# A change to a kernel

A Trainium2 kernel in raw Bass. Each change is traced through the code before it is run; then its result is given, and at the end why.

## The inputs

From the reference program:

~~~python
D_MODEL = 1024
BATCH = 1
SEQ = 512
DEPTH = 2
HEAD_DIM = 64
ROPE_THETA = 10000.0
NORM_EPS = 1e-6
D_FF = 4 * D_MODEL
Q_BLOCK = 128
A_HEADS = D_MODEL // (2 * HEAD_DIM)
IDX_HEADS = 4
DSA_TOPK = 256
B_HEADS = D_MODEL // (2 * HEAD_DIM)
B_KV_GROUPS = 2
CMP_BLOCK = 32
CMP_STRIDE = 16
CMP_HIDDEN = 256
SLC_BLOCK = 64
SLC_TOPN = 16
WINDOW = 512
C_HEADS = D_MODEL // (2 * HEAD_DIM)
EVEN_SPLITS = (A_HEADS * HEAD_DIM, HEAD_DIM, HEAD_DIM, IDX_HEADS * HEAD_DIM, HEAD_DIM, IDX_HEADS, B_HEADS * HEAD_DIM, 6 * B_KV_GROUPS * HEAD_DIM, 3 * B_HEADS)
EVEN_IN = sum(EVEN_SPLITS)
EVEN_MIX = (A_HEADS + B_HEADS) * HEAD_DIM
ODD_MIX = C_HEADS * 2 * HEAD_DIM
ODD_IN = 3 * ODD_MIX
DEPTH_2 = 1
GRID_W = 64
N_META = 16
EPS = 1e-6
NA_HEADS = 8
NA_HEAD_DIM = 64
NA_WIDTH = NA_HEADS * NA_HEAD_DIM
NA_WIN_H = 8
NA_WIN_W = 16
HG_HEADS = 4
HG_DK = 128
HG_DV = 128
HG_KDIM = HG_HEADS * HG_DK
HG_VDIM = HG_HEADS * HG_DV
HG_CHUNK = 16
D_FF_2 = 4 * D_MODEL
IN_COLS = sum(IN_SPLIT)
def setup_inputs(seed=0):
    out = dict(first_inputs(seed))
    for name, value in second_inputs(seed + 1).items():
        if name != "x":
            out[name + "_2"] = value
    return out
def setup_inputs(seed=0):
    import zlib
    import numpy as np
    out = dict(_drawn_inputs(seed))
    spreads = {}
    factors = {'even_cmp_pe': 7.324,
     'odd_lambda': 8.0,
     'hg_norm_2': 3.653,
     'na_rpb_2': 8.0,
     'hg_lb_logits_2': 5.391}
    for name, (base, spread) in spreads.items():
        noise = np.random.default_rng([zlib.crc32(name.encode()), seed]).standard_normal(out[name].shape)
        drawn = base * np.exp(spread * noise) if base else spread * noise
        out[name] = jnp.asarray(drawn.astype(out[name].dtype))
    for name, factor in factors.items():
        out[name] = (out[name] * factor).astype(out[name].dtype)
    return out
~~~

## The kernel

This version passes the check below. Parts that the changes do not touch are left out, as marked.

~~~python
import math
from contextlib import ExitStack
import numpy as np
import concourse.bass as bass
from concourse import mybir
F32 = mybir.dt.float32
BF16 = mybir.dt.bfloat16
U8 = mybir.dt.uint8
R32 = mybir.dt.float32r
ALU = mybir.AluOpType
ACT = mybir.ActivationFunctionType
AX = mybir.AxisListType
T = 512
D = 1024
NT = 4
KT = 8
# ... lines 17 to 26 left out
ROW_NAMES = [("mix_norm_g", 16), ("mlp_norm_g", 16), ("norm_mix_2", 8), ("norm_mlp_2", 8),
             ("hg_lb_logits_2", 16), ("even_cmp_pe", 32), ("odd_subln_g", 1), ("hg_norm_2", 4)]
ROW_AT = {}
for _n, _k in ROW_NAMES:
    ROW_AT[_n] = sum(k for _, k in ROW_NAMES[:len(ROW_AT)])
NROWS = sum(k for _, k in ROW_NAMES)
def shape_constants():
# ... lines 34 to 36 left out
    c["c_cos"] = np.tile(np.cos(ang), (4, 1)).astype(np.float32)
    c["c_sin"] = np.tile(np.sin(ang), (4, 1)).astype(np.float32)
    rot = np.zeros((128, 128), np.float32)
    for b in (0, 64):
        for d in range(32):
            rot[b + 32 + d, b + d] = -1.0
            rot[b + d, b + 32 + d] = 1.0
    c["c_rot"] = rot
    c["c_ident"] = np.eye(128, dtype=np.float32)
# ... lines 46 to 67 left out
    def next(self, *names):
        self.n += self.by
        for name in names:
            assert Signal.counting or self.n <= self.values[name], name
            if Signal.counting:
                self.values[name] = self.n
        return self.sem, self.by
    def at(self, name):
        return self.sem, 1 if Signal.counting else self.values[name]
# ... lines 77 to 88 left out
def build(nc, ins, out):
    ctx = ExitStack()
    with ctx:
# ... lines 92 to 98 left out
        banks = ctx.enter_context(nc.psum_tensor("banks", [128, 8, 512], F32))[:, :, :]
        bank = [banks[:, i, :] for i in range(8)]
        h = sb("h", [128, NT, D])
        rows = sb("rows", [NROWS, 128])
        ident = sb("k_c_ident", [128, 128])
# ... lines 104 to 107 left out
        uTh = sb("uTh", [128, KT, T], R32)
        uTl = sb("uTl", [128, KT, T], R32)
        uM = sb("uM", [128, KT, 2 * META], R32)
# ... lines 111 to 114 left out
        ARENA = 17920
# ... lines 116 to 118 left out
        cols = sb("cols", [128, 128])
# ... lines 120 to 130 left out
        cosT = sb("k_c_cos", [128, T])
        sinT = sb("k_c_sin", [128, T])
        rotm = sb("k_c_rot", [128, 128])
# ... lines 134 to 141 left out
        xs = [big[:, ARENA - (i + 1) * D:ARENA - i * D] for i in range(NT)]
# ... lines 143 to 155 left out
        def regions(at, *shapes):
            views = []
            for shape in shapes:
                views.append(region(at, shape))
                at += int(np.prod(shape[1:]))
            return views, at
        def col(name, k):
            return cols[:, ROW_AT[name] + k:ROW_AT[name] + k + 1]
        x_in = [signal(f"x_in{i}", 16) for i in range(NT)]
        ident_in, rows_in, rope_in = signal("ident_in", 16), signal("rows_in", 16), signal("rope_in", 16)
# ... lines 166 to 171 left out
        stored = signal("stored", 16)
        p_mm, p_turn, p_rot = signal("p_mm"), signal("p_turn"), signal("p_rot")
# ... lines 174 to 177 left out
        v_norm, v_up, v_max, v_prob, v_top = [signal(n) for n in ("v_norm", "v_up", "v_max", "v_prob", "v_top")]
        v_misc, v_hg, v_sum, v_go = [signal(n) for n in ("v_misc", "v_hg", "v_sum", "v_go")]
# ... lines 180 to 182 left out
        def wsrc(name, r0, kts, c0, ncols):
            return ins[name][r0:r0 + kts * 128, c0:c0 + ncols].rearrange("(k p) n -> p k n", p=128)
# ... lines 185 to 204 left out
        for g in range(2):
            fm_piece(("in", f"qa{g * 2}"), "even_w_in", g * 256)
            piece(("in", f"qb{g * 2}"), 8, 256, [
                ((lambda v, k=k, s=s: v[:, k, :].rearrange("p (j g d) -> p g j d", g=2, j=2)[:, s]),
                 ins["even_w_in"][k * 128:(k + 1) * 128, 964 + s * 256 + g * 128:964 + s * 256 + (g + 1) * 128]
                 .rearrange("p (j d) -> p j d", j=2)) for s in range(2) for k in range(KT)])
            for c in range(2):
                piece(("w1", c, g), 8, 256, [(whole, ins["even_cmp_w1"][0, c][g * 1024:(g + 1) * 1024, :].rearrange(
                    "(k p) n -> p k n", p=128))], True)
        for c in range(2):
            src = ins["even_w_out"][:, c * 512:(c + 1) * 512]
# ... lines 216 to 222 left out
        for tag, up, down in (("mlp0", "mlp_up_0", "mlp_down_0"), ("mlp1", "mlp_up_1", "mlp_down_1"),
                              ("mlp2", "w_up_2_0", "w_down_2_0")):
            for q in range(4):
                for g in range(4):
                    fm_piece((tag, "up", q, g), up, q * 1024 + g * 256)
                for c in range(2):
                    for g in range(2):
                        rows_q = ins[down][q * 1024:(q + 1) * 1024, c * 512:(c + 1) * 512]
# ... lines 231 to 258 left out
        ORDER, TAKES, SPLITS = [], [], []
# ... lines 260 to 264 left out
        def stage_no(key):
            if to_third(key):
                return 2
            return [k for k in ORDER if not to_third(k)].index(key) % 2
# ... lines 269 to 271 left out
        def halves_of(key):
            kts, ncols, _, _ = SPEC[key]
            b = SPLITS.index(key) % 2
            return WH[b][:, 0:kts * ncols], WL[b][:, 0:kts * ncols]
        def take(pe, key):
            kts, ncols, _, raw = SPEC[key]
            if Signal.counting:
                TAKES.append(key)
                if key[3:4] != ("P",):
                    if key not in ORDER:
                        ORDER.append(key)
                    if key in LOADED_EARLY:
                        ORDER.append(LOADED_EARLY[key])
                elif key[4] == 0:
                    ORDER.extend(key[0:3] + c for c in BLOCKS)
                if not raw:
                    SPLITS.append(key)
# ... lines 289 to 292 left out
            return [x.rearrange("p (k n) -> p k n", n=ncols) for x in halves_of(key)]
        at_split = {}
        def whole_of(key):
            if key[3:4] != ("P",):
                return stage_of(key), piece_in[stage_no(key)].at(key)
            c = SEVEN[key[4]][1]
            if c in ("t1", "t2", "t3", "t4"):
                return (SB if c in ("t2", "t4") else SA), v_sum.at(key[0:3] + (c,))
            return stage_of(key[0:3] + c), piece_in[stage_no(key[0:3] + c)].at(key[0:3] + c)
        def split(e, key, ahead=1):
            last = TAKES.index(key) + ahead
            while at_split[e] <= min(last, len(TAKES) - 1):
                k = TAKES[at_split[e]]
                at_split[e] += 1
                if SPEC[k][3]:
                    continue
                n = SPLITS.index(k)
                hi, lo = halves_of(k)
                source, ready = whole_of(k)
                if e == "act":
                    act = engine[e]
                    act.wait_ge(*ready)
                    if n >= 2:
                        act.wait_ge(*p_mm.at(("free", SPLITS[n - 2])))
                    act.activation(hi, source, ACT.Copy).then_inc(*a_hi.next(k))
                else:
                    dve = engine[e]
                    dve.wait_ge(*a_hi.at(k))
                    dve.tensor_tensor(lo, source, hi.bitcast(F32), ALU.subtract).then_inc(*v_lo.next(k))
        def split_part(e, key, x, parts):
            assert TAKES[at_split[e]] == key
            n = SPLITS.index(key)
            hi, lo = halves_of(key)
            source, ready = whole_of(key)
            s = slice(x * 2048 // parts, (x + 1) * 2048 // parts)
            last = x == parts - 1
            if e == "act":
# ... lines 330 to 336 stand in the diff
                dve.wait_ge(*a_hi.at((key, x)))
                dve.tensor_tensor(lo[:, s], source[:, s], hi[:, s].bitcast(F32), ALU.subtract).then_inc(
                    *v_lo.next((key, x), *([key] if last else [])))
            if last:
                at_split[e] += 1
        engine = {}
        def wait_used(sp, key):
            if SPEC[key][3]:
                sp.wait_ge(*p_mm.at(("free", key)))
            elif is_block(key):
                q = key[0:3]
                if key[3:] == (0, 0):
                    sp.wait_ge(*v_lo.at(q + ("P", 0)))
                    sp.wait_ge(*v_sum.at(q + ("t1",)))
                elif key[3:] == (0, 1):
                    sp.wait_ge(*v_lo.at(q + ("P", 4)))
                    sp.wait_ge(*v_sum.at(q + ("t4",)))
                else:
                    if key[3:] == (1, 1):
                        sp.wait_ge(*v_lo.at(q + ("P", 3)))
                    sp.wait_ge(*v_sum.at(q + ("t3",)))
            else:
                sp.wait_ge(*v_lo.at(key))
        def load_piece(sp, n):
            key = ORDER[n]
            kts, ncols, parts, _ = SPEC[key]
            before = [k for k in ORDER[:n] if stage_no(k) == stage_no(key)]
            if before:
                wait_used(sp, before[-1])
            if key == ("w1", 0, 0):
                sp.wait_ge(*p_turn.at(("n0", KT - 1)))
            elif stage_no(key) == 2 and key[0] != "w1" and key[2] == 0:
                sp.wait_ge(*p_turn.at(({"mlp0": "n1", "mlp1": "n3", "mlp2": "n5"}[key[0]], 1, 7)))
            v = stage_of(key).rearrange("p (k n) -> p k n", n=ncols)
            for dst, src in parts:
                sp.dma_start(dst(v), src).then_inc(*piece_in[stage_no(key)].next(key))
        def products(pe, outp, pairs, start, stop):
            n = len(pairs)
            for k, (lh, ll, rh, rl) in enumerate(pairs):
                for m, (x, y) in enumerate(((lh, rh), (lh, rl), (ll, rh))):
                    t = pe.matmul(outp, x, y, start=(start and k == 0 and m == 0), stop=(stop and k == n - 1 and m == 2))
            return t
        def tokens(k, t0, n):
            if t0 == T:
                return uMh[:, k, 0:n], uMl[:, k, 0:n]
            return uTh[:, k, t0:t0 + n], uTl[:, k, t0:t0 + n]
        def fm(pe, outp, w, c0, tag, n0=0, n=T):
            wh, wl = w
            for k in range(KT):
                if tag is not None:
                    pe.wait_ge(*v_part.at((tag, k)))
                t = products(pe, outp, [(wh[:, k, c0:c0 + 128], wl[:, k, c0:c0 + 128], *tokens(k, n0, n))],
                             k == 0, k == KT - 1)
            return t
        def fm_meta(pe, outp, w, c0, ks=range(KT)):
            wh, wl = w
            for k in ks:
                pe.matmul(outp[:, 0:2 * META], wh[:, k, c0:c0 + 128], uM[:, k, :], start=(k == 0), stop=False)
                t = pe.matmul(outp[:, 0:META], wl[:, k, c0:c0 + 128], uMh[:, k, :], start=False, stop=(k == KT - 1))
            return t
        def tm(pe, outp, w, t0, part, ncols, k0):
            wh, wl = w
# ... lines 399 to 412 stand in the diff
                act.wait_ge(*x_in[i].at("x"))
                if i >= 2:
                    act.wait_ge(*a_sq.now(1))
                act.activation(Q[i % 2], h[:, i, :], ACT.Square, accum_out=nrm[:, i, 0:1]).then_inc(*a_sq.next(("n0", i)))
            yield
        def act_norm(act):
            act.wait_ge(*v_misc.at("cols"))
            for k in range(KT):
                act.wait_ge(*p_turn.at(("n0", k)))
                act.activation(uTh[:, k, 0:T], bank[k], ACT.Copy, scale=col("mix_norm_g", k)).then_inc(*a_part.next(("n0", k)))
            yield
        def dve_norm(dve):
            for i in range(NT):
# ... lines 426 to 433 stand in the diff
                                         in1=uTh[:, k, 0:T].bitcast(F32), op0=ALU.mult, op1=ALU.subtract).then_inc(
                    *v_part.next(("n0", k)))
            yield
        def pool_norm(pool, tag, twice=False):
            for i in range(NT):
                pool.wait_ge(*v_norm.at((tag, "ms", i)))
                pool.tensor_tensor(nrm[:, i, 5:6], nrm[:, i, 4:5], half[:, 0:1], ALU.pow).then_inc(*g_pow.next((tag, i)))
                if twice:
                    pool.wait_ge(*v_norm.at((tag, "ms2", i)))
                    pool.tensor_tensor(nrm[:, i, 8:9], nrm[:, i, 7:8], half[:, 0:1], ALU.pow).then_inc(
                        *g_pow.next((tag, "2", i)))
            yield
        def pe_add(pe, tag, lhs, nk, ready, free, banks=range(8), cs=range(2)):
            for c in cs:
                for g in range(nk // 4):
                    key = tag + (c, g)
                    wh, wl = take(pe, key)
                    ready(pe, g)
                    for i in range(NT):
                        if g == 0:
                            free(pe, c, i)
                        t = products(pe, bank[banks[c * 4 + i]], [(*lhs(g * 4 + k, i), wh[:, k, :], wl[:, k, :]) for k in range(4)],
                                     g == 0, g == nk // 4 - 1)
                        names = [(tag, c, i)] if g == nk // 4 - 1 else []
                        if i == NT - 1:
                            names.append(("free", key))
                        if names:
                            t.then_inc(*p_mm.next(*names))
                        yield
        def act_add(act, tag, nk):
            for c in range(2):
                for g in range(nk // 4):
                    split("act", tag + (c, g))
                    yield
        def dve_add(dve, tag, nk, banks=range(8)):
            for c in range(2):
                for g in range(nk // 4):
# ... lines 471 to 476 left out
        def pe_add_norm(pe, tag, lhs, ready, free, norm, banks, half=None):
# ... lines 478 to 496 left out
        def pe_turned(pe, norm, i):
            ph, j = divmod(i, 2)
            pe.wait_ge(*v_norm.at((norm, "x", i)))
            if i == 2:
                pe.wait_ge(*v_part.at((norm, 0, KT - 1)))
            for k in (0, 4, 1, 5, 2, 6, 3, 7):
                t = pe.transpose(norm_rows(norm, ph, k)[:, j * 128:(j + 1) * 128], xn[i][:, k * 128:(k + 1) * 128], ident)
                if j and k >= 4:
                    t.then_inc(*p_turn.next((norm, ph, k)))
        def act_parts(act, norm, ph):
            _, gname, g0 = NORMS[norm]
            s = slice(ph * 256, ph * 256 + 256)
            for k in range(KT):
                if k < 4:
                    act.wait_ge(*p_turn.at((norm, ph, k + 4)))
# ... lines 512 to 515 left out
        def dve_parts(dve, norm, ph):
            _, gname, g0 = NORMS[norm]
            s = slice(ph * 256, ph * 256 + 256)
            for k in range(KT):
# ... lines 520 to 552 left out
        def dve_add_norm(dve, tag, norm, banks):
# ... lines 554 to 564 left out
            def mean(i):
                dve.wait_ge(*a_sq.at((tag, 1, i)))
                dve.tensor_tensor(nrm[:, i, 0:1], nrm[:, i, 0:1], nrm[:, i, 1:2], ALU.add).then_inc(*v_norm.next((norm, i)))
                dve.wait_ge(*v_norm.now())
                dve.tensor_scalar(nrm[:, i, 4:5], nrm[:, i, 0:1], 1.0 / D, EPS, ALU.mult, ALU.add).then_inc(
                    *v_norm.next((norm, "ms", i)))
                if gain:
                    dve.wait_ge(*a_sq.at((tag, 1, i, "gain")))
                    dve.tensor_tensor(nrm[:, i, 2:3], nrm[:, i, 2:3], nrm[:, i, 3:4], ALU.add).then_inc(*v_norm.next((norm, "g", i)))
                    dve.wait_ge(*v_norm.now())
                    dve.wait_ge(*g_pow.at((norm, i)))
                    dve.tensor_scalar(nrm[:, i, 6:7], nrm[:, i, 2:3], nrm[:, i, 5:6], nrm[:, i, 5:6], ALU.mult,
                                      ALU.mult).then_inc(*v_norm.next((norm, "sq", i)))
                    dve.wait_ge(*v_norm.now())
                    dve.tensor_scalar(nrm[:, i, 7:8], nrm[:, i, 6:7], 1.0 / D, EPS, ALU.mult, ALU.add).then_inc(
                        *v_norm.next((norm, "ms2", i)))
            def scaled(i):
                dve.wait_ge(*g_pow.at((norm, "2", i) if gain else (norm, i)))
                if gain:
                    dve.tensor_scalar(xn[i], xn[i], nrm[:, i, 5:6], nrm[:, i, 8:9], ALU.mult, ALU.mult).then_inc(
                        *v_norm.next((norm, "x", i)))
                elif norm == "final":
                    dve.scalar_tensor_tensor(out=h[:, i, :], in0=h[:, i, :], scalar=nrm[:, i, 5:6], in1=fgain,
                                             op0=ALU.mult, op1=ALU.mult).then_inc(*v_norm.next((norm, "x", i)))
                else:
                    dve.tensor_scalar(xn[i], h[:, i, :], nrm[:, i, 5:6], None, ALU.mult).then_inc(*v_norm.next((norm, "x", i)))
# ... lines 591 to 595 left out
            if norm == "final":
                dve.wait_ge(*gain_in.at("final"))
# ... lines 598 to 615 left out
            if gain:
                for i in range(NT):
                    dve.scalar_tensor_tensor(out=h[:, i, :], in0=h[:, i, :], scalar=nrm[:, i, 5:6], in1=fgain,
                                             op0=ALU.mult, op1=ALU.mult).then_inc(*v_norm.next((norm, "h", i)))
            yield
        def pe_first(pe, norm, w, banks):
            for ph in range(2):
# ... lines 623 to 625 left out
                for f in range(2):
                    for k in range(KT):
                        pe.wait_ge(*v_part.at((norm, ph, k)))
                        t = products(pe, bank[banks[f]][:, ph * 256:ph * 256 + 256],
                                     [(w[0][:, k, f * 128:(f + 1) * 128], w[1][:, k, f * 128:(f + 1) * 128],
                                       *tokens(k, ph * 256, 256))], k == 0, k == KT - 1)
# ... lines 632 to 883 left out
        def pe_rope(pe, r, hook=None):
            w = None
            for n in range(len(r.units) + 2):
                if n >= 2:
# ... lines 888 to 893 left out
                    else:
                        pe.wait_ge(*rope_in.at("rot"))
                    pe.matmul(bank[3 + m % 2], rotm, r.buf(m), start=True, stop=True).then_inc(*p_rot.next(r.units[m][0]))
# ... lines 897 to 924 left out
        def pool_rope(pool, r):
            for n in range(len(r.units)):
# ... lines 927 to 932 left out
                else:
                    pool.wait_ge(*rope_in.at("rot"))
                pool.tensor_tensor(TT[2 * n % 4][:, 0:T], r.buf(n), cosT, ALU.mult).then_inc(*g_cos.next(name))
                yield
        def dve_rope(dve, r, hook=None):
            for n in range(len(r.units) + 2):
                if n >= 2:
# ... lines 940 to 946 left out
                    else:
                        dve.wait_ge(*rope_in.at("rot"))
                    dve.tensor_tensor(TT[(2 * m + 1) % 4][:, 0:T], bank[3 + m % 2], sinT, ALU.mult).then_inc(
                        *v_rope.next((name, "sin")))
# ... lines 951 to 961 left out
        (qaT, kaT, va, qiT, kiT, qbT, kcT, ksT, vsb, kwT, vcT, vw), at = regions(
            0, [128, 4, T], [128, T], [128, 4, 64], [128, 2, T], [128, T], [128, 4, T], [128, T], [128, T],
            [128, 4, 128], [128, T], [128, T], [128, 4, 128])
# ... lines 965 to 971 left out
        pe_cols = cols[:, ROW_AT["even_cmp_pe"]:ROW_AT["even_cmp_pe"] + 32]
        r_index = Rope("n0", [("ki", ("in", "ki"), 0, kiT, 1.0), ("qi0", ("in", "ki"), 1, qiT[:, 0, :], 1.0),
# ... lines 974 to 1065 left out
        def pe_kc(pe):
# ... lines 1067 to 1071 left out
            pe.matmul(bank[3], rotm, r_kc.buf(0), start=True, stop=True).then_inc(*p_rot.next("kc"))
# ... lines 1073 to 1081 left out
        def dve_kc(dve):
            split("dve", ("in", "kc"))
            dve.wait_ge(*p_rot.at("kc"))
            dve.tensor_tensor(TT[1][:, 0:T], bank[3], sinT, ALU.mult).then_inc(*v_rope.next(("kc", "sin")))
# ... lines 1086 to 1092 left out
        def pool_kc(pool):
            pool.wait_ge(*a_rope.at("kc"))
            pool.wait_ge(*v_rope.at("ka"))
            pool.tensor_tensor(TT[0][:, 0:T], r_kc.buf(0), cosT, ALU.mult).then_inc(*g_cos.next("kc"))
# ... lines 1097 to 1108 left out
        def dve_blocks(dve, c):
            dve.wait_ge(*shifted_in[c].at("X"))
            if c == 0:
                dve.wait_ge(*a_sq.at(("n0", 3)))
# ... lines 1113 to 1123 left out
        def pool_blocks(pool):
            pool.wait_ge(*g_misc.at("lev"))
            pool.dma_start(w2s, ins["even_cmp_w2"].rearrange("o c (f p) d -> p (o c f) d", p=128)).then_inc(*w2_in.next("w2"))
# ... lines 1127 to 1322 left out
        def pe_flip(pe, n):
            b, p = turned(n), PX[n % 4]
            pe.wait_ge(*v_prob.at(("even", n)))
            pe.wait_ge(*(a_flip.at(("even", n - 1)) if n else v_rope.at((ER[0][0], "sin"))))
            for g in range(2):
                for k in range(width(n) // 128):
                    s = slice(k * 128, (k + 1) * 128)
                    t = pe.transpose(b[:, g, s], p[:, g, s], ident)
# ... lines 1331 to 1392 left out
        def pe_er(pe, m, x):
            name, key, part, _ = ER[m]
            if x == 2:
# ... lines 1396 to 1398 left out
                pe.matmul(er_turned(m), rotm, er_buf(m), start=True, stop=True).then_inc(*p_rot.next(name))
                return
            if x == 0:
# ... lines 1402 to 1405 left out
                elif m:
                    pe.wait_ge(*v_rope.at((ER[m - 1][0], "sin")))
# ... lines 1408 to 1420 left out
        def pool_er(pool, m):
# ... lines 1422 to 1424 left out
            pool.tensor_tensor(TT[2 * m % 4][:, 0:T], er_buf(m), cosT, ALU.mult).then_inc(*g_cos.next(name))
        def dve_er(dve, m):
# ... lines 1427 to 1429 left out
            dve.tensor_tensor(TT[(2 * m + 1) % 4][:, 0:T], er_turned(m), sinT, ALU.mult).then_inc(*v_rope.next((name, "sin")))
# ... lines 1431 to 1434 left out
        def split_er(name, n):
            for n0, key in ER_SPLITS.items():
                if n0 <= n < n0 + 4:
                    split_part(name, key, n - n0, 4)
# ... lines 1439 to 1581 left out
        meta_gain = cols[:, ROW_AT["norm_mix_2"]:ROW_AT["norm_mix_2"] + KT].unsqueeze(2).to_broadcast([128, KT, META])
        meta_y = Q[1][:, 0:KT * META].rearrange("p (k n) -> p k n", n=META)
        def pool_meta(pool):
            pool.wait_ge(*a_sq.at((("mlp0", "down", 3), 1, 3)))
            pool.dma_start(Q[0][0:META, :], ins["meta_tokens_2"]).then_inc(*meta_in.next("meta"))
            yield
            pool.wait_ge(*v_norm.at(("meta", "ms")))
# ... lines 1589 to 1596 left out
        def dve_meta(dve):
            dve.wait_ge(*a_sq.at("meta"))
            dve.tensor_scalar(nrm[0:META, 0, 10:11], nrm[0:META, 0, 11:12], 1.0 / D, EPS, ALU.mult, ALU.add).then_inc(
                *v_norm.next(("meta", "ms")))
            dve.wait_ge(*g_pow.at("meta"))
            dve.tensor_scalar(Q[0][0:META, :], Q[0][0:META, :], nrm[0:META, 0, 9:10], None, ALU.mult).then_inc(
                *v_norm.next(("meta", "x")))
            yield
        def pe_meta_columns(pe):
            pe.wait_ge(*v_norm.at(("meta", "x")))
            pe.wait_ge(*values_taken(3))
            for k in range(KT):
                t = pe.transpose(bank[3][:, k * META:(k + 1) * META], Q[0][0:META, k * 128:(k + 1) * 128],
                                 ident[0:META, 0:META])
            t.then_inc(*p_turn.next("meta"))
            yield
        def dve_meta_columns(dve):
            dve.wait_ge(*p_turn.at("meta"))
            dve.tensor_tensor(meta_y, bank[3][:, 0:KT * META].rearrange("p (k n) -> p k n", n=META), meta_gain,
# ... lines 1616 to 1625 left out
        def pool_lambda(pool):
            pool.wait_ge(*p_turn.at(("n2", 1, 7)))
            pool.dma_start(lamb, bass.AP(ins["odd_lambda"].tensor, 0, [[0, 128], [1, 256]])).then_inc(*lambda_in.next("l"))
# ... lines 1629 to 1653 left out
        def pe_dr(pe):
            for m in range(len(DR) + 1):
# ... lines 1656 to 1663 left out
                for hf in range(2):
# ... lines 1665 to 1670 left out
                    if hf == 0 and m:
# ... lines 1672 to 1675 left out
                        else:
                            pe.wait_ge(*v_rope.at((DR[m - 2][0], "sin")))
                        pe.matmul(bank[7], rotm, dr_buf(m - 1), start=True, stop=True).then_inc(*p_rot.next(before))
# ... lines 1679 to 1696 left out
        def pool_dr(pool):
            for m in range(len(DR) + 1):
                if m:
# ... lines 1700 to 1703 left out
                    pool.tensor_tensor(TT[2 * (m - 1) % 4][:, 0:T], dr_buf(m - 1), cosT, ALU.mult).then_inc(*g_cos.next(name))
                yield
                yield
        def dve_dr(dve):
            for m in range(len(DR) + 1):
# ... lines 1709 to 1711 left out
                if m:
# ... lines 1713 to 1716 left out
                    dve.tensor_tensor(TT[(2 * m - 1) % 4][:, 0:T], bank[7], sinT, ALU.mult).then_inc(
                        *v_rope.next((name, "sin")))
# ... lines 1719 to 1777 left out
        def pe_diff_flip(pe, n):
# ... lines 1779 to 1781 left out
            for k in range(i + 1):
                t = pe.transpose(bank[3][:, k * 128:(k + 1) * 128], diff_p(n, 0)[:, k * 128:(k + 1) * 128], ident)
# ... lines 1784 to 1791 left out
        def pe_diff_out(pe, n):
# ... lines 1793 to 1797 left out
            if i == 0 and hh >= 2:
                pe.wait_ge(*v_part.at(("rows", hh - 2)))
# ... lines 1800 to 1812 left out
        def act_rows_square(act, hh):
            act.wait_ge(*p_out.at(("diff", hh * 4 + 3)))
            if hh >= 2:
                act.wait_ge(*v_norm.at(("rows", hh - 2, "ms")))
            elif hh == 1:
                act.wait_ge(*v_part.at("meta"))
            act.activation(Q[hh % 2][:, 0:T], head_bank(hh), ACT.Square).then_inc(*a_sq.next(("rows", hh)))
        def dve_rows_total(dve, hh):
            ss, r = row_norm(hh)
            dve.wait_ge(*a_sq.at(("rows", hh)))
            dve.tensor_reduce(ss, by_rows(Q[hh % 2][:, 0:T]), AX.X, ALU.add).then_inc(*v_norm.next(("rows", hh, "ss")))
            dve.wait_ge(*v_norm.now())
            dve.tensor_scalar(ss, ss, 1.0 / 128, EPS, ALU.mult, ALU.add).then_inc(*v_norm.next(("rows", hh, "ms")))
        def pool_rows_total(pool, hh):
            ss, r = row_norm(hh)
            pool.wait_ge(*v_norm.at(("rows", hh, "ms")))
            pool.tensor_tensor(r, ss, half[:, 0:4], ALU.pow).then_inc(*g_pow.next(("rows", hh)))
        def dve_rows_scale(dve, hh):
            ss, r = row_norm(hh)
            dve.wait_ge(*g_pow.at(("rows", hh)))
            if hh >= 2:
                dve.wait_ge(*p_flip.at(("rows", hh - 2)))
            dve.tensor_tensor(by_rows(OQ[:, hh % 2, :]), by_rows(head_bank(hh)), r.unsqueeze(2).to_broadcast([128, 4, 128]),
                              ALU.mult).then_inc(*v_norm.next(("rows", hh)))
        def pe_rows_turn(pe, hh):
            pe.wait_ge(*v_norm.at(("rows", hh)))
            for i in range(NT):
                s = slice(i * 128, (i + 1) * 128)
                t = pe.transpose(head_bank(hh)[:, s], OQ[:, hh % 2, s], ident)
            t.then_inc(*p_flip.next(("rows", hh)))
        def act_rows_turn(act, hh):
            act.wait_ge(*p_flip.at(("rows", hh)))
            act.wait_ge(*v_misc.at("subg"))
            act.activation(oTh[:, hh, :], head_bank(hh), ACT.Copy, scale=subg).then_inc(*a_part.next(("rows", hh)))
        def dve_rows_rest(dve, hh):
            dve.wait_ge(*a_part.at(("rows", hh)))
            dve.scalar_tensor_tensor(out=oTl[:, hh, :], in0=head_bank(hh), scalar=subg, in1=oTh[:, hh, :].bitcast(F32),
                                     op0=ALU.mult, op1=ALU.subtract).then_inc(*v_part.next(("rows", hh)))
# ... lines 1851 to 1925 left out
        def pe_out1_half(pe):
# ... lines 1927 to 1932 left out
            pe.wait_ge(*v_part.at(("rows", 3)))
            for i in range(NT):
                if i == 0:
                    pe.wait_ge(*a_rope.at("dq7"))
                elif i == 1:
                    pe.wait_ge(*v_rope.at(("dq7", "sin")))
# ... lines 1939 to 1946 left out
            pe.wait_ge(*v_part.at(("rows", 6)))
# ... lines 1948 to 1950 left out
            pe.wait_ge(*v_part.at(("rows", 7)))
# ... lines 1952 to 1957 left out
        def pe_out1(pe):
            def ready(pe, g):
                pe.wait_ge(*v_part.at(("rows", 7)))
            def free(pe, c, i):
                pe.wait_ge(*v_part.at(("rows", 7)))
            return pe_add_norm(pe, ("out1",), out1_rows, ready, free, "n3", BANKS["out1"], pe_out1_half(pe))
        (nq, nk, nv, nbr), at = regions(0, [128, 4, T], [128, 4, T + 2 * META], [128, 4, T], [128, 2, 896])
# ... lines 1965 to 2070 left out
        def pool_pad(pool):
            pool.wait_ge(*p_turn.at(("n4", 1, 7)))
            pool.dma_start(winm, ins["c_win"]).then_inc(*win_in.next("win"))
            pool.dma_start(pad.rearrange("h a b -> (h a) b"), ins["c_zero"]).then_inc(*zero_in.next("zero"))
            pool.wait_ge(*zero_in.at("zero"))
            pool.dma_start(pad[:, :, 48:79], ins["na_rpb_2"].rearrange("o h a b -> (o h) a b")).then_inc(*pad_in.next("pad"))
            pool.wait_ge(*pad_in.at("pad"))
            yield
        def pool_bias(pool, hh):
# ... lines 2080 to 2082 left out
            elif hh == 2:
                pool.wait_ge(*v_norm.at(("n4", 3)))
# ... lines 2085 to 2201 left out
        def pe_na_flip(pe, n):
# ... lines 2203 to 2210 left out
            for g in range(2):
                for k in range(4):
                    s = slice(k * 128, (k + 1) * 128)
                    pe.transpose(bank[3 + g][:, s], q[:, g, s], ident)
            if n + 1 < len(NA):
                pe.wait_ge(*v_max.at(("na", n + 1, "s")))
            for g in range(2):
                t = pe.transpose(NA_META_T[:, g * 128:(g + 1) * 128], q[:, g, T:T + META], ident)
# ... lines 2219 to 2304 left out
        lg = cols[:, ROW_AT["hg_lb_logits_2"]:ROW_AT["hg_lb_logits_2"] + 16].rearrange("p (a l k) -> p a l k", a=2, l=2)
        def gate_part(hd, x, d):
            return region(HG0 + hd % 2 * GSET + GATE_AT[x, d], [128, T if x == "Q" else W])
        def crossed(hd, x, d, m, n, at=0):
# ... lines 2309 to 2370 left out
        for hd in range(4):
            row = slots_of(BESIDE[hd])
            for li in range(7):
# ... lines 2374 to 2376 left out
                if hd and li in (0, 1, 2, 4):
                    SLOTS.append(({0: "keys", 1: "state", 2: "o", 4: "turn"}[li], hd - 1))
                SLOTS += share[1:]
        row = slots_of(BEHIND)
        SLOTS += row[:2] + [("keys", 3)] + row[2:5] + [("state", 3)] + row[5:8] + [("o", 3)] + row[8:14] + [("turn", 3)] + row[14:]
# ... lines 2382 to 2408 left out
        def pe_fill(pe, job, c):
# ... lines 2410 to 2432 left out
            else:
                wh, wl = fill_w[job[0]]
                per = KT // parts_of(job)
# ... lines 2436 to 2496 left out
        def dve_diag(dve, hd):
            dve.wait_ge(*p_hg.at(("diag", hd)))
            dve.tensor_tensor(chunks(AT(hd)), chunks(fill_bank(("diag", hd))), ident.unsqueeze(1).to_broadcast([128, 4, 128]),
# ... lines 2500 to 2580 left out
        def pe_keys(pe, hd):
            for d in range(2):
# ... lines 2583 to 2585 left out
                for c in range(4):
                    t = pe.transpose(b[:, c * 128:(c + 1) * 128], gate_part(hd, "K", d)[:, c * 128:(c + 1) * 128], ident)
                t.then_inc(*p_hg.next((hd, "kh", d)))
            pe_rest_free(pe, hd, "km")
            pe.transpose(rest_bank(hd, "km")[0:META, 0:128], gate_part(hd, "K", 0)[:, T:W], ident).then_inc(*p_hg.next((hd, "km")))
# ... lines 2591 to 2677 left out
        def pe_turn(pe, hd):
            pe_rest_free(pe, hd, "oh")
            pe.wait_ge(*v_hg.at((hd, "oh")))
            for c in range(4):
                t = pe.transpose(rest_bank(hd, "oh")[:, c * 128:(c + 1) * 128], oh[:, c, :], ident)
# ... lines 2683 to 2686 left out
        MIXED = [region(HG0 + 2 * GSET, [128, T]), region(NVM_AT, [128, T]), P[2][:, 0:T], cosT, sinT, selF, Q[1][:, T:2 * T],
# ... lines 2688 to 2716 left out
        def pe_slots(pe):
            for t in range(len(SLOTS)):
# ... lines 2719 to 2723 left out
                else:
                    {"keys": pe_keys, "state": pe_state, "o": pe_o, "turn": pe_turn}[s[0]](pe, s[1])
# ... lines 2726 to 2748 left out
        def dve_slots(dve):
            for t in range(len(SLOTS) + 5):
# ... lines 2751 to 2753 left out
                if s[0] == "turn":
# ... lines 2755 to 2768 left out
                    dve_normed(dve, slot(t - 5)[1])
                if slot(t - 2) == ("level", 0, 0):
                    dve_gain(dve)
                if ended(t - 3)[0] == "y" and ended(t - 3)[1] >= 8:
                    dve_mixed(dve, ended(t - 3)[1])
                if fill_piece(begun(t - 2)):
                    split("dve", fill_piece(begun(t - 2)))
                yield
        def pool_slots(pool):
            for t in range(len(SLOTS) + 5):
                s, job = slot(t), ended(t)
                if s[0] == "level":
                    pool_level(pool, s[1], s[2])
                if ended(t - 1)[0] == "z":
                    pool_gates(pool, *ended(t - 1)[1:])
                if slot(t - 1)[0] == "o":
                    pool_squares(pool, slot(t - 1)[1])
                if slot(t - 4)[0] == "o":
                    pool_pow(pool, slot(t - 4)[1])
                if job[0] == "y" and job[1] >= 8:
                    pool_mix(pool, job[1])
                yield
        def pe_out2(pe):
            def ready(pe, g):
                pe.wait_ge(*v_part.at(("mix", g * 4 + 3)))
            def free(pe, c, i):
                if c == 0 and i < 2:
                    pe.wait_ge(*v_hg.at(("y", 14 + i)))
                elif c == 0:
                    pe.wait_ge(*v_hg.at((3, "at", 6)))
                elif i == 3:
                    pe.wait_ge(*a_hg.at((3, "o")))
                else:
                    pe.wait_ge(*v_hg.at((3, "ohT")))
            return pe_add_norm(pe, ("out2",), uT_rows, ready, free, "n5", BANKS["out2"])
        out_v = out.rearrange("a (i p) d -> (a p) i d", p=128)
        def sp_program(sp):
# ... lines 2806 to 2812 stand in the diff
                "norm_mix_2": ins["norm_mix_2"].rearrange("l (k p) -> (l k) p", p=128),
                "norm_mlp_2": ins["norm_mlp_2"].rearrange("l (k p) -> (l k) p", p=128),
                "hg_lb_logits_2": ins["hg_lb_logits_2"].rearrange("a l (k p) -> (a l k) p", p=128),
                "even_cmp_pe": ins["even_cmp_pe"].rearrange("o c (l2 l) d -> (o c l2) (l d)", l=2),
                "odd_subln_g": ins["odd_subln_g"],
# ... lines 2818 to 2839 stand in the diff
            pe_blocks(pe, 0, 0)
            run(pe_rope(pe, r_query, pe_query_hook))
            pe_er(pe, 0, 0)
            pe_er(pe, 0, 1)
            pe_blocks(pe, 1, 1)
            for x in range(3):
                pe_er(pe, *divmod(2 + x, 3))
            run(pe_compressed(pe), pe_even(pe))
            run(pe_mlp(pe, "mlp0", "n1", "n2"))
            run(pe_values(pe), pe_meta_columns(pe), pe_diff(pe))
            run(pe_mlp(pe, "mlp1", "n3", "n4"))
            run(pe_nq(pe), pe_nk(pe), pe_nv(pe), pe_na(pe))
            run(pe_slots(pe), pe_out2(pe))
# ... lines 2853 to 2860 stand in the diff
            run(act_rope(act, r_query, act_query_hook))
            act_er(act, 0)
            act_blocks(act, 1, 1)
            act_gelu(act)
            act_er(act, 1)
            run(act_even(act), act_add_norm(act, ("out0",), "n1", P[4][:, 0:512]))
            run(act_mlp(act, "mlp0", "n2"))
            run(act_meta(act), act_values(act), act_lambda(act), act_meta_columns(act))
            run(act_diff(act), act_add_norm(act, ("out1",), "n3"))
            run(act_mlp(act, "mlp1", "n4"))
            run(act_nq(act), act_nk(act), act_nv(act), act_bounds(act), act_na(act))
            run(act_slots(act))
            run(act_add_norm(act, ("out2",), "n5"))
            run(act_mlp(act, "mlp2", "final"))
        def dve_program(dve):
# ... lines 2876 to 2884 stand in the diff
            split("dve", ("w1", 0, 0))
            run(dve_gate(dve), dve_rope(dve, r_query, dve_query_hook))
            dve_er(dve, 0)
            split("dve", ("w1", 1, 1))
            dve_gelu(dve)
            run(dve_compressed(dve), dve_even(dve), dve_add_norm(dve, ("out0",), "n1", BANKS["out0"]))
            run(dve_mlp(dve, "mlp0", "n2"))
            run(dve_meta(dve), dve_values(dve), dve_lambda(dve))
            run(dve_meta_columns(dve), dve_meta_rest(dve))
            run(dve_diff(dve), dve_add_norm(dve, ("out1",), "n3", BANKS["out1"]))
            run(dve_mlp(dve, "mlp1", "n4"))
            run(dve_nq(dve), dve_nk(dve), dve_nv(dve), dve_bounds(dve), dve_na(dve))
            run(dve_slots(dve))
            run(dve_add_norm(dve, ("out2",), "n5", BANKS["out2"]))
            run(dve_mlp(dve, "mlp2", "final"))
        def pool_program(pool):
            pool.dma_start(big[:, X0 + 1792:X0 + 1920], ins["c_causal"]).then_inc(*masks_in.next("masks"))
            pool.dma_start(big[:, X0 + 1920:X0 + 2048], ins["c_cmp"]).then_inc(*masks_in.next("masks"))
            pool.wait_ge(*v_misc.at("half"))
            run(pool_norm(pool, "n0"))
            pool.wait_ge(*masks_in.at("masks"))
            pool.wait_ge(*ident_in.at("ident"))
            pool.tensor_copy(causal, big[:, X0 + 1792:X0 + 1920])
            pool.tensor_copy(cmpm, big[:, X0 + 1920:X0 + 2048])
            pool.tensor_copy(identb, ident).then_inc(*g_misc.next("masks"))
            pool.wait_ge(*piece_in[1].at(ORDER[1]))
            pool.dma_start(big[:, X0:X0 + 896], ins["c_lev"]).then_inc(*lev_in.next("lev"))
            pool.wait_ge(*lev_in.at("lev"))
            pool.tensor_copy(lev, big[:, X0:X0 + 896]).then_inc(*g_misc.next("lev"))
            run(pool_rope(pool, r_index), pool_kc(pool), pool_rope(pool, r_keys), pool_blocks(pool))
            run(pool_rope(pool, r_query))
            pool_er(pool, 0)
            run(pool_gelu(pool))
            pool_er(pool, 1)
            run(pool_even(pool))
            run(pool_norm(pool, "n1"), pool_norm(pool, "n2"), pool_lambda(pool))
            run(pool_meta(pool), pool_diff(pool))
            run(pool_norm(pool, "n3"))
            pool.wait_ge(*p_turn.at(("n3", 1, 7)))
            pool.dma_start(fgain, bass.AP(ins["final_norm_g"].tensor, 0, [[0, 128], [1, D]])).then_inc(*gain_in.next("fg"))
# ... lines 2925 to 2930 left out
            pool.wait_ge(*p_turn.at(("n5", 1, 7)))
            pool.dma_start(fgain, bass.AP(ins["norm_final_2"].tensor, 0, [[0, 128], [1, D]])).then_inc(*gain_in.next("final"))
            run(pool_norm(pool, "final"))
# ... lines 2934 to 2940 left out
        def _(sp):
            sp_program(sp)
# ... lines 2943 to 2958 left out
def kernel(**inputs):
# ... lines 2960 to 2964 left out
    ins = {}
    for n, a in arrays.items():
        ins[n] = nc.dram_tensor(n, a.shape, mybir.dt.from_np(a.dtype), kind="ExternalInput").ap()
    for n in ("even_w_in", "even_w_out"):
        ins[n] = ins[n][0]
    for n in ("odd_w_in", "odd_w_out", "w_in_2", "w_na_out_2", "w_hg_out_2", "w_o_2", "w_up_2", "w_down_2"):
        ins[n + "_0"] = ins[n][0]
    for k in range(2):
        ins[f"mlp_up_{k}"] = ins["mlp_w_up"][k]
        ins[f"mlp_down_{k}"] = ins["mlp_w_down"][k]
    out = nc.dram_tensor("out", (1, T, D), F32, kind="ExternalOutput").ap()
    build(nc, ins, out)
    r = run_bass_kernel_spmd(nc, [arrays], core_ids=[0])
    return r.results[0]["out"]
~~~

## The check

Each version is built for the chip and then run in the instruction-level simulator with its race detector on. The run must end, and the outputs must be finite and agree with the reference within bounds. A version can fail by a data race, a semaphore race, a deadlock, NaN or inf, wrong values, a read of memory that it has not written, or a refusal by the build. The simulator fills memory that was never written with NaN and refuses most reads of bytes that still belong to an earlier tile.

## Change 1, to the kernel above

~~~diff
--- before.py
+++ after.py
@@ -330,7 +330,8 @@
                 act = engine[e]
                 if x == 0:
                     act.wait_ge(*ready)
-                    act.wait_ge(*p_mm.at(("free", SPLITS[n - 2])))
+                    if n >= 2:
+                        act.wait_ge(*p_mm.at(("free", SPLITS[n - 2])))
                 act.activation(hi[:, s], source[:, s], ACT.Copy).then_inc(*a_hi.next((key, x), *([key] if last else [])))
             else:
                 dve = engine[e]
@@ -399,14 +400,21 @@
             return products(pe, outp, [(*tokens(k0 + k, t0, part), wh[:, k, 0:ncols], wl[:, k, 0:ncols])
                                        for k in range(4)], k0 == 0, k0 == 4)
         def pe_norm(pe):
+            pe.wait_ge(*ident_in.at("ident"))
+            pe.wait_ge(*rows_in.at("rows"))
+            pe.transpose(bank[7][:, 384:384 + NROWS], rows[:, :], ident[0:NROWS, 0:NROWS]).then_inc(*p_turn.next("cols"))
+            def turn(i, k):
+                t = pe.transpose(bank[k][:, i * 128:(i + 1) * 128], xs[i][:, k * 128:(k + 1) * 128], ident)
+                if i == NT - 1:
+                    t.then_inc(*p_turn.next(("n0", k)))
             for i in range(NT):
                 pe.wait_ge(*v_norm.at(("n0", "x", i)))
-                if i == 0:
-                    pe.wait_ge(*ident_in.at("ident"))
-                for k in range(KT):
-                    t = pe.transpose(bank[k][:, i * 128:(i + 1) * 128], xs[i][:, k * 128:(k + 1) * 128], ident)
-                    if i == NT - 1:
-                        t.then_inc(*p_turn.next(("n0", k)))
+                for k in range(KT if i > 1 else KT - 1):
+                    turn(i, k)
+                if i == 1:
+                    pe.wait_ge(*v_misc.at("cols"))
+                    turn(0, KT - 1)
+                    turn(1, KT - 1)
             yield
         def act_squares(act):
             for i in range(NT):
@@ -426,8 +434,13 @@
                 dve.wait_ge(*a_sq.at(("n0", i)))
                 dve.tensor_scalar(nrm[:, i, 4:5], nrm[:, i, 0:1], 1.0 / D, EPS, ALU.mult, ALU.add).then_inc(
                     *v_norm.next(("n0", "ms", i)))
+                if i == 1:
+                    dve.wait_ge(*p_turn.at("cols"))
+                    dve.tensor_copy(cols[:, 0:NROWS], bank[7][:, 384:384 + NROWS]).then_inc(*v_misc.next("cols"))
                 dve.wait_ge(*g_pow.at(("n0", i)))
                 dve.tensor_scalar(xs[i], h[:, i, :], nrm[:, i, 5:6], None, ALU.mult).then_inc(*v_norm.next(("n0", "x", i)))
+            for x in range(4):
+                split_part("dve", TAKES[0], x, 4)
             for k in range(KT):
                 dve.wait_ge(*a_part.at(("n0", k)))
                 dve.scalar_tensor_tensor(out=uTl[:, k, 0:T], in0=bank[k], scalar=col("mix_norm_g", k),
@@ -2806,7 +2819,19 @@
             x_v = ins["x"].rearrange("a (i p) d -> (a p) i d", p=128)
             for i in range(NT):
                 sp.dma_start(h[:, i, :], x_v[:, i, :]).then_inc(*x_in[i].next("x"))
-            sp.dma_start(ident, ins["c_ident"]).then_inc(*ident_in.next("ident"))
+            load_piece(sp, 0)
+            load_piece(sp, 1)
+            sp.dma_start(cosT, ins["c_cos"]).then_inc(*rope_in.next("cos"))
+            sp.dma_start(sinT, ins["c_sin"]).then_inc(*rope_in.next("sin"))
+            sp.dma_start(rotm, ins["c_rot"]).then_inc(*rope_in.next("rot"))
+            for n in range(2, len(ORDER)):
+                load_piece(sp, n)
+            for i in range(NT):
+                sp.wait_ge(*v_norm.at(("final", "x", i)))
+                sp.dma_start(out_v[:, i, :], h[:, i, :]).then_inc(*stored.next("out"))
+            sp.wait_ge(*stored.at("out"))
+        def act_rows(act):
+            act.dma_start(ident, ins["c_ident"]).then_inc(*ident_in.next("ident"))
             views = {
                 "mix_norm_g": ins["mix_norm_g"].rearrange("l (k p) -> (l k) p", p=128),
                 "mlp_norm_g": ins["mlp_norm_g"].rearrange("l (k p) -> (l k) p", p=128),
@@ -2818,22 +2843,8 @@
                 "hg_norm_2": ins["hg_norm_2"].rearrange("l (k p) -> (l k) p", p=128),
             }
             for n, k in ROW_NAMES:
-                sp.dma_start(rows[ROW_AT[n]:ROW_AT[n] + k, :], views[n]).then_inc(*rows_in.next("rows"))
-            load_piece(sp, 0)
-            load_piece(sp, 1)
-            sp.dma_start(cosT, ins["c_cos"]).then_inc(*rope_in.next("cos"))
-            sp.dma_start(sinT, ins["c_sin"]).then_inc(*rope_in.next("sin"))
-            sp.dma_start(rotm, ins["c_rot"]).then_inc(*rope_in.next("rot"))
-            for n in range(2, len(ORDER)):
-                load_piece(sp, n)
-            for i in range(NT):
-                sp.wait_ge(*v_norm.at(("final", "x", i)))
-                sp.dma_start(out_v[:, i, :], h[:, i, :]).then_inc(*stored.next("out"))
-            sp.wait_ge(*stored.at("out"))
+                act.dma_start(rows[ROW_AT[n]:ROW_AT[n] + k, :], views[n]).then_inc(*rows_in.next("rows"))
         def pe_program(pe):
-            pe.wait_ge(*rows_in.at("rows"))
-            pe.wait_ge(*ident_in.at("ident"))
-            pe.transpose(bank[7][:, 0:NROWS], rows[:, :], ident[0:NROWS, 0:NROWS]).then_inc(*p_turn.next("cols"))
             run(pe_norm(pe))
             run(pe_rope(pe, r_index))
             run(pe_tokens(pe), pe_index(pe), pe_kc(pe), pe_rope(pe, r_keys))
@@ -2853,8 +2864,10 @@
             run(pe_mlp(pe, "mlp2", "n5", "final"))
         def act_program(act):
             engine["act"], at_split["act"] = act, 0
+            act_rows(act)
             run(act_squares(act))
-            split("act", TAKES[0], 0)
+            for x in range(4):
+                split_part("act", TAKES[0], x, 4)
             run(act_norm(act), act_rope(act, r_index))
             run(act_tokens(act), act_index(act), act_kc(act), act_rope(act, r_keys))
             act_blocks(act, 0, 0)
@@ -2876,9 +2889,6 @@
             engine["dve"], at_split["dve"] = dve, 0
             taking["k"] = dve_topk(dve)
             dve.memset(half, -0.5).then_inc(*v_misc.next("half"))
-            dve.wait_ge(*p_turn.at("cols"))
-            dve.tensor_copy(cols[:, 0:NROWS], bank[7][:, 0:NROWS]).then_inc(*v_misc.next("cols"))
-            split("dve", TAKES[0], 0)
             run(dve_norm(dve), dve_rope(dve, r_index))
             run(dve_tokens(dve), dve_index(dve), dve_kc(dve), dve_rope(dve, r_keys, dve_keys_hook))
             dve_blocks(dve, 1)
~~~

### Trace

1. The hunks, in order:
   - `split_part`: the ACT wait on `p_mm` "free" becomes conditional on `n >= 2`.
   - `pe_norm`: takes over the ident and rows waits. It transposes `rows` into bank 7, columns 384 onward, and delays bank 7's first two token blocks behind `v_misc` "cols".
   - `dve_norm`: copies `cols` out of bank 7 at i = 1. It then splits `TAKES[0]` in four parts before the `uTl` loop.
   - `sp_program` / `act_rows`: the ident load and the eight row loads move from SP to ACT; the rest of SP keeps its order.
   - `pe_program`: drops the early waits and the transpose to columns 0:NROWS.
   - `act_program`: calls `act_rows`, and replaces `split` by four `split_part` calls.
   - `dve_program`: drops the early `cols` copy and the early `split`.

2. Shape of the moved transpose. NROWS = 16+16+8+8+16+32+1+4 = 101. The output is `bank[7][:, 384:485]`, inside 512 fp32 columns and one 2 KiB bank. The input is [101, 128] and the identity is [101, 101], both in SBUF. TensorE writes PSUM and VectorE reads it into SBUF, so the operands are legal.

3. Can token blocks overwrite the raw columns before the copy? Block i = 3 of bank 7 covers columns 384:512, which overlaps 384:485.
   - Trip i = 0 runs `range(KT - 1)`, banks 0 to 6, columns 0:128.
   - Trip i = 1 runs banks 0 to 6, columns 128:256, then `pe.wait_ge(*v_misc.at("cols"))`, then `turn(0, 7)` and `turn(1, 7)`.
   - Trips i = 2 and 3 run all eight banks.

   Every write to bank 7 after the first therefore follows the DVE copy's increment. The copy itself waits for `p_turn.at("cols")`, which is attached to the transpose.

4. The Trainium skill, on PSUM, says that two engines in one bank and quadrant collide even at disjoint columns. That makes the delay of `turn(0, 7)` matter although its columns are 0:128. During the copy PE can only write banks 0 to 6, so DVE on bank 7 meets nobody. ACT reads bank k only after `p_turn` ("n0", k), raised by the i = 3 transpose, PE's last n0 write to that bank. DVE reads bank k after `a_part` ("n0", k), while ACT may be on bank k+1. Those are different banks.

5. Are all blocks of xs covered? Bank 7 receives i = 0 and 1 in the delayed pair, then 2 and 3. `xs[0]` and `xs[1]` were both waited for through `v_norm` ("n0", "x", 0) and (…, 1) before the pair. `turn` takes i as an argument, so no loop variable leaks. Increments occur only for i = 3 with k = 0..7 in order, so ("n0", 7) is still the last, and the stage-2 load that waits on it still finds xs fully read.

6. Does a cycle appear among PE, DVE and Pool?
   - PE first needs ident and rows from DMAs issued by ACT with no prior wait, then raises `p_turn` = 1.
   - DVE at i = 0 needs `a_sq` and `g_pow`. Pool gets `v_misc` "half" = 1 from the memset and `v_norm` "ms" 0 from DVE.
   - DVE at i = 1 raises "ms" 1, waits for `p_turn` = 1, copies (`v_misc` = 2), then writes `xs[1]`.
   - PE needs "x" 0, then "x" 1, then `v_misc` = 2. All are produced without any later PE action.

   The graph advances.

7. Semaphore values. `v_misc` counts half = 1 and cols = 2, both raised by DVE in order as before. `rows_in` takes eight increments of 16, and its only printed waiter, PE, asks for the name's last value, 128. Eight DMAs share the semaphore, but only the full total is awaited, so no partial count can satisfy it. `ident_in` is one DMA, 16. DMA from the ACT queue is an ordinary HWDGE copy.

8. Does DVE use `cols` too early on its own engine? The Trainium skill warns that same-engine read-after-write through a pointer scalar is not safe by order alone. The scalar `col("mix_norm_g", k)` is read after `a_part` ("n0", k), and `act_norm` began with `act.wait_ge(*v_misc.at("cols"))`. The completion thus comes back through ACT.

9. `split_part` on ACT for `TAKES[0]`. n = `SPLITS.index(key)` is 0 for the first non-raw take, so the guarded `SPLITS[n - 2]` is never formed as index -2. At x = 0 it waits for the piece, and parts are 0:512, 512:1024, 1024:1536 and 1536:2048. Is the piece 2048 wide? `r_index` opens with ("in", "ki") parts 0 and 1. The printed fm pieces step by 256 columns and `fm` uses eight k tiles of 128-column parts, which gives 8·256 = 2048. The SPEC line of this key is left out; nothing printed contradicts the size.

10. Counters of the split. `a_hi` now goes 1, 2, 3, 4 and `v_lo` likewise; the last part also names the whole key. `v_lo.at(key)` = 4 stands for all four, since DVE queues are FIFO. Later values come from the counting pass, so they shift on both sides. Each DVE part waits for its `a_hi` (key, x), which also carries the piece's arrival. `at_split` rises once at x = 3, on both engines, so the following `split` starts at index 1. The assert `TAKES[at_split[e]] == key` sees index 0 all four times.

11. New order of the split on DVE: after all four xs, before `uTl`. Could that stall? ACT's parts follow `act_squares`, which needs only x loads and earlier squares, and then `piece_in` of piece 0, which SP loads with no wait. So DVE's waits are met before `act_norm` matters. SP's later load into piece 0's stage waits for `v_lo` and simply comes later; PE's norm work, Pool's wait on `ORDER[1]` and the rope constants precede it in SP's stream.

12. Removed waits. PE's ident and rows waits reappear at the head of `pe_norm`, ahead of every transpose. Pool's wait on `ident_in` is unchanged. `act_rows` is defined before `act_program` runs, and `views` moves with its loop.

13. Weighing. No fault was found. The riskiest new access is the cols transpose parked in bank 7, where i = 3 tokens and DVE's read meet; `pe.wait_ge(*v_misc.at("cols"))` before `turn(0, KT - 1)` orders it. The forecast is that the version builds, ends and agrees with the reference. The remaining doubt lies in the left-out SPEC line for the first piece.

Verdict before the run: it passes the check (chance of passing: 92 in 100).

### Result

The version passed the check. It also gave the right result on a Trainium2 chip.

## Why change 1 passed

A near version failed with a data race:

~~~text
PsumBankConflict: PSUM bank conflict (core 0): DVE READ(banks) and the earlier PE WRITE(banks) both use PSUM bank 7, partitions 0-31, and nothing orders them: the earlier instruction is PE instruction #9 and engine DVE is only synchronized with PE instructions through #1.
Prior Instruction I-4136 :  PE Matmult out=[dt.float32@banks_set+3584:[[4096, 128], [1, 128]]] in=[dt.float32@k_c_ident_set:[[128, 128], [1, 128]], dt.float32@big_set+17792:[[17920, 128], [1, 128]]] start_tensor_calc=True stop_tensor_calc=True is_transpose=True tile_size=(128, 128) tile_position=(0, 0) 
[cut]
~~~

From that version to this one:

~~~diff
--- before.py
+++ after.py
@@ -404,12 +404,16 @@
             pe.wait_ge(*rows_in.at("rows"))
             pe.transpose(bank[7][:, 384:384 + NROWS], rows[:, :], ident[0:NROWS, 0:NROWS]).then_inc(*p_turn.next("cols"))
+            def turn(i, k):
+                t = pe.transpose(bank[k][:, i * 128:(i + 1) * 128], xs[i][:, k * 128:(k + 1) * 128], ident)
+                if i == NT - 1:
+                    t.then_inc(*p_turn.next(("n0", k)))
             for i in range(NT):
                 pe.wait_ge(*v_norm.at(("n0", "x", i)))
-                if i == NT - 1:
+                for k in range(KT if i > 1 else KT - 1):
+                    turn(i, k)
+                if i == 1:
                     pe.wait_ge(*v_misc.at("cols"))
-                for k in range(KT):
-                    t = pe.transpose(bank[k][:, i * 128:(i + 1) * 128], xs[i][:, k * 128:(k + 1) * 128], ident)
-                    if i == NT - 1:
-                        t.then_inc(*p_turn.next(("n0", k)))
+                    turn(0, KT - 1)
+                    turn(1, KT - 1)
             yield
         def act_squares(act):
~~~

The easiest break is the DVE copy of the columns out of bank 7, `dve.tensor_copy(cols[:, 0:NROWS], bank[7][:, 384:384 + NROWS])`, which now comes at i = 1, after DVE has already raised ("n0", "x", 0). That signal lets PE start the first tokens' transposes while the copy is still pending.

Here `range(KT if i > 1 else KT - 1)` keeps the first two trips in banks 0 to 6. `pe.wait_ge(*v_misc.at("cols"))` then precedes `turn(0, KT - 1)` and everything later in bank 7.

The near version made that wait only at i = NT - 1, just before columns 384:512 would be overwritten. Its PE instruction #1 is the cols transpose, so #2 to #9 are i = 0, k = 0 to 7. Number 9 writes offset 3584 = 7·512, columns 0:128, from 17792 = 16896 + 896, which is `xs[0]` at k = 7. DVE knew PE only through #1.

The columns are disjoint, yet the message names bank 7, partitions 0-31. The rule is in both the message and the Trainium skill's PSUM page: two engines in one bank and quadrant need ordering, whatever the columns.

In the earlier kernel the copy stood before `run(dve_norm(dve), ...)`, so every "x" signal that PE waited for came after it.

The trace in hindsight. The forecast was right, for the true reason. Steps 3 and 4 decided it: step 3 ran trips 0 and 1 and placed the `v_misc` wait before bank 7's first token block, and step 4 applied the bank rule to columns 0:128, exactly the near version's conflict. Recounting NROWS = 101, columns 384:485 and the trips agrees.

Step 9 rested on the left-out SPEC line and on inference for the first piece's width of 2048; the pass settles that the four parts build and run correctly. The run on the chip also returned the right result.

To carry over. When a temporary is parked in unused columns of a PSUM bank that another engine will read, check that every TensorE write to that bank and quadrant, not only one to the same columns, is ordered before or after the read.
